# A change to a kernel

A Trainium2 kernel in Tile for eight cores. Each change is traced through the code before it is run; then its result is given, and at the end why.

## The reference

~~~python
import jax, jax.numpy as jnp
from jax import lax
import numpy as np
D_MODEL = 1024
BATCH = 1
SEQ = 256
DEPTH = 2
CHUNK = 64
D_MIX = D_MODEL
POOL_WINDOWS = (2, 4, 8, 16)
N_POOL_GROUPS = len(POOL_WINDOWS)
D_POOL = D_MIX // 4
POOL_GC = D_POOL // N_POOL_GROUPS
D_SGU = D_MIX // 2
SGU_HEADS = 4
SGU_HD = D_SGU // SGU_HEADS
SGU_BLOCK = 128
D_CONV = D_MIX - D_POOL - D_SGU
CONV_W = 3
D_IN = D_POOL + 2 * D_SGU + 3 * D_CONV
SPLITS = (D_POOL, D_POOL + D_SGU, D_POOL + 2 * D_SGU, D_POOL + 2 * D_SGU + D_CONV, D_POOL + 2 * D_SGU + 2 * D_CONV)
D_FF = (7 * D_MODEL) // 2
N_EXPERTS = 8
TOP_K = 2
N_DENSE = (DEPTH + 1) // 2
N_MOE = DEPTH // 2
EPS = 1e-6
kernel_name = "hybrid_pool_sgu_shortconv_moe"
def rmsnorm(x, g):
    xf = x.astype(jnp.float32)
    y = xf * lax.rsqrt(jnp.mean(xf * xf, axis=-1, keepdims=True) + EPS)
    return (y * g.astype(jnp.float32)).astype(x.dtype)
def layernorm(x, g, b):
    xf = x.astype(jnp.float32)
    mu = jnp.mean(xf, axis=-1, keepdims=True)
    var = jnp.mean(jnp.square(xf - mu), axis=-1, keepdims=True)
    y = (xf - mu) * lax.rsqrt(var + EPS)
    return (y * g.astype(jnp.float32) + b.astype(jnp.float32)).astype(x.dtype)
def swiglu(h, w_gate, w_up, w_down):
    return (jax.nn.silu(h @ w_gate) * (h @ w_up)) @ w_down
def pool_mixer(a, pool_w, pool_scale):
    bsz, seq, _ = a.shape
    af = a.astype(jnp.float32).reshape(bsz, seq, N_POOL_GROUPS, POOL_GC)
    cs = jnp.cumsum(af, axis=1)
    pos = jnp.arange(seq)
    outs = []
    for g, w in enumerate(POOL_WINDOWS):
        c = cs[:, :, g]
        c_prev = jnp.pad(c, ((0, 0), (w, 0), (0, 0)))[:, :seq]
        count = jnp.minimum(pos + 1, w).astype(jnp.float32)[None, :, None]
        outs.append((c - c_prev) / count - af[:, :, g])
    d = jnp.stack(outs, axis=2).astype(a.dtype)
    y = jnp.einsum("bsgc,gcd->bsgd", d, pool_w)
    return y.reshape(bsz, seq, D_POOL) * pool_scale
def sgu_mixer(u, v, ln_g, ln_b, w_s, b_s):
    bsz, seq, _ = u.shape
    n_blk = seq // SGU_BLOCK
    vn = layernorm(v, ln_g, ln_b).reshape(bsz, n_blk, SGU_BLOCK, SGU_HEADS, SGU_HD)
    cid = jnp.arange(SGU_BLOCK) // CHUNK
    mask = (cid[:, None] >= cid[None, :]).astype(w_s.dtype)
    mixed = jnp.einsum("hij,bnjhc->bnihc", w_s * mask, vn) + b_s.T[None, None, :, :, None]
    return u * mixed.reshape(bsz, seq, D_SGU)
def short_conv_mixer(gb, gc, xc, conv_w):
    z = gc * xc
    zc = lax.conv_general_dilated(
        z, conv_w[:, None, :], window_strides=(1,), padding=[(CONV_W - 1, 0)],
        dimension_numbers=("NWC", "WIO", "NWC"), feature_group_count=D_CONV)
    return gb * zc
def token_mixer(h, w_in, pool_w, pool_scale, sgu_ln_g, sgu_ln_b, sgu_w, sgu_b, conv_w, group_g, w_out):
    p = h @ w_in
    a, u, v, gb, gc, xc = jnp.split(p, list(SPLITS), axis=-1)
    y_a = pool_mixer(a, pool_w, pool_scale)
    y_b = sgu_mixer(u, v, sgu_ln_g, sgu_ln_b, sgu_w, sgu_b)
    y_c = short_conv_mixer(gb, gc, xc, conv_w)
    y = jnp.concatenate([
        rmsnorm(y_a, group_g[:D_POOL]),
        rmsnorm(y_b, group_g[D_POOL:D_POOL + D_SGU]),
        rmsnorm(y_c, group_g[D_POOL + D_SGU:]),
    ], axis=-1)
    return y @ w_out
def moe_ffn(h, router_w, router_b, w_gate, w_up, w_down):
    bsz, seq, d = h.shape
    t = h.reshape(bsz * seq, d)
    logits = t.astype(jnp.float32) @ router_w.astype(jnp.float32) + router_b.astype(jnp.float32)
    top_v, top_i = lax.top_k(logits, TOP_K)
    gates = jax.nn.softmax(top_v, axis=-1)
    combine = jnp.sum(jax.nn.one_hot(top_i, N_EXPERTS, dtype=jnp.float32) * gates[..., None], axis=1)
    out = jnp.zeros((bsz * seq, d), jnp.float32)
    for e in range(N_EXPERTS):
        y_e = swiglu(t, w_gate[e], w_up[e], w_down[e])
        out = out + combine[:, e:e + 1] * y_e.astype(jnp.float32)
    return out.astype(h.dtype).reshape(bsz, seq, d)
def setup_float32(seed: int = 0) -> dict:
    key = jax.random.key(0)
    ks = jax.random.split(key, 24)
    def nrm(k, shape, scale):
        return jax.random.normal(k, shape, jnp.float32) * scale
    return {
        "x": nrm(ks[0], (BATCH, SEQ, D_MODEL), 1.0),
        "norm1_g": 1.0 + nrm(ks[1], (DEPTH, D_MODEL), 0.05),
        "w_in": nrm(ks[2], (DEPTH, D_MODEL, D_IN), D_MODEL ** -0.5),
        "pool_w": nrm(ks[3], (DEPTH, N_POOL_GROUPS, POOL_GC, POOL_GC), POOL_GC ** -0.5),
        "pool_scale": 1.0 + nrm(ks[4], (DEPTH, D_POOL), 0.1),
        "sgu_ln_g": 1.0 + nrm(ks[5], (DEPTH, D_SGU), 0.05),
        "sgu_ln_b": nrm(ks[6], (DEPTH, D_SGU), 0.02),
        "sgu_w": nrm(ks[7], (DEPTH, SGU_HEADS, SGU_BLOCK, SGU_BLOCK), SGU_BLOCK ** -0.5),
        "sgu_b": 1.0 + nrm(ks[8], (DEPTH, SGU_HEADS, SGU_BLOCK), 0.05),
        "conv_w": nrm(ks[9], (DEPTH, CONV_W, D_CONV), CONV_W ** -0.5),
        "group_g": 1.0 + nrm(ks[10], (DEPTH, D_MIX), 0.05),
        "w_out": nrm(ks[11], (DEPTH, D_MIX, D_MODEL), D_MIX ** -0.5),
        "norm2_g": 1.0 + nrm(ks[12], (DEPTH, D_MODEL), 0.05),
        "ffn_w_gate": nrm(ks[13], (N_DENSE, D_MODEL, D_FF), D_MODEL ** -0.5),
        "ffn_w_up": nrm(ks[14], (N_DENSE, D_MODEL, D_FF), D_MODEL ** -0.5),
        "ffn_w_down": nrm(ks[15], (N_DENSE, D_FF, D_MODEL), D_FF ** -0.5),
        "router_w": nrm(ks[16], (N_MOE, D_MODEL, N_EXPERTS), D_MODEL ** -0.5),
        "router_b": nrm(ks[17], (N_MOE, N_EXPERTS), 0.01),
        "moe_w_gate": nrm(ks[18], (N_MOE, N_EXPERTS, D_MODEL, D_FF), D_MODEL ** -0.5),
        "moe_w_up": nrm(ks[19], (N_MOE, N_EXPERTS, D_MODEL, D_FF), D_MODEL ** -0.5),
        "moe_w_down": nrm(ks[20], (N_MOE, N_EXPERTS, D_FF, D_MODEL), D_FF ** -0.5),
        "final_g": 1.0 + nrm(ks[21], (D_MODEL,), 0.05),
    }
def reference_float32(x, norm1_g, w_in, pool_w, pool_scale, sgu_ln_g, sgu_ln_b, sgu_w, sgu_b, conv_w,
              group_g, w_out, norm2_g, ffn_w_gate, ffn_w_up, ffn_w_down, router_w, router_b,
              moe_w_gate, moe_w_up, moe_w_down, final_g):
    for l in range(DEPTH):
        h = rmsnorm(x, norm1_g[l])
        x = x + token_mixer(h, w_in[l], pool_w[l], pool_scale[l], sgu_ln_g[l], sgu_ln_b[l],
                            sgu_w[l], sgu_b[l], conv_w[l], group_g[l], w_out[l])
        h = rmsnorm(x, norm2_g[l])
        j = l // 2
        if l % 2 == 0:
            x = x + swiglu(h, ffn_w_gate[j], ffn_w_up[j], ffn_w_down[j])
        else:
            x = x + moe_ffn(h, router_w[j], router_b[j], moe_w_gate[j], moe_w_up[j], moe_w_down[j])
    return rmsnorm(x, final_g)
_drawn_inputs = setup_float32
def setup_float32(seed=0):
    import zlib
    import numpy as np
    out = dict(_drawn_inputs(seed))
    spreads = {}
    factors = {'sgu_ln_b': 3.386, 'router_b': 4.577}
    for name, (base, spread) in spreads.items():
        noise = np.random.default_rng([zlib.crc32(name.encode()), seed]).standard_normal(out[name].shape)
        drawn = base * np.exp(spread * noise) if base else spread * noise
        out[name] = __import__('jax').numpy.asarray(drawn.astype(out[name].dtype))
    for name, factor in factors.items():
        out[name] = (out[name] * factor).astype(out[name].dtype)
    return out
def setup_inputs():
    return {k: jnp.asarray(v).astype(jnp.bfloat16) for k, v in setup_float32(0).items()}
def reference(**inputs):
    out = reference_float32(**{k: v.astype(jnp.float32) for k, v in inputs.items()})
    return jax.tree.map(lambda v: v.astype(jnp.bfloat16), out)
~~~

## The kernel

This version passes the check below. Parts that the changes do not touch are left out, as marked.

~~~python
import contextlib
import numpy as np
import ml_dtypes
import concourse.bass as bass
from concourse import mybir
G = [list(range(8))]
BF = mybir.dt.bfloat16
F32 = mybir.dt.float32
U32 = mybir.dt.uint32
AF = mybir.ActivationFunctionType
OP = mybir.AluOpType
EPS = 1e-6
CAP = 88
DEPTH = 3
DEEP = 6
OVERFLOW = True
C8 = ("core_a", "core_b", "hbm")
C4 = ("core_a", "core_b")
def input_shard_spec():
    return {
        "pool_w": (None, C4, None, "hbm"),
        "pool_scale": (None, C8),
# ... lines 23 to 38 left out
def _tables():
    bf = ml_dtypes.bfloat16
    ident = np.eye(128, dtype=np.float32)
    ustrict = np.triu(np.ones((128, 128), np.float32), 1)
    ones = np.ones((128, 128), np.float32)
# ... lines 44 to 55 left out
    iota = np.tile(np.arange(CAP, dtype=np.float32)[None], (128, 1))
# ... lines 57 to 68 left out
def kernel(tc, ins, outs):
# ... lines 70 to 75 left out
    NCH = 7
    FC = 512
    NCB = 644 + CAP
    NR = (256 + CAP - 1) // CAP - 1
    state = {"bulk": [], "depth": DEPTH}
    def bulk(o, s):
        d = nc.sync.dma_start(out=o, in_=s)
        if len(state["bulk"]) >= state["depth"]:
            tc.add_manual_dep(d.ins, state["bulk"][-state["depth"]].ins.name,
                              mybir.DependencyInfo(mybir.DependencyClass.Sync, mybir.DependencyReason.DATA),
                              reason="pace")
        state["bulk"].append(d)
    with contextlib.ExitStack() as es:
        P = es.enter_context(tc.sbuf_pool(name="persist", bufs=1))
        PS = es.enter_context(tc.psum_pool(name="pps", bufs=1))
        cnt = [0]
        def ps(shape, dt=F32, tag="ps"):
            cnt[0] += 1
            return PS.tile(shape, dt, name=f"ps{cnt[0]}", tag=tag, bufs=4)
        def pt_(shape, dt, name):
            return P.tile(shape, dt, name=name)
        wg = [pt_([128, 8, FC], BF, f"wg{i}") for i in range(5)]
        wu = [pt_([128, 8, FC], BF, f"wu{i}") for i in range(5)]
# ... lines 99 to 101 left out
        wd = [pt_([128, 4, 1024], BF, f"wd{i}") for i in range(6)]
        def load_chunk(i, gu=True, dn=True):
            for (t, src) in ((wg[i], "moe_w_gate"), (wu[i], "moe_w_up")) if gu else ():
                v = ins[src][0, 0].rearrange("(k p) f -> p k f", p=128)
                for k in range(0, 8, 2):
                    bulk(t[:, k:k + 2, :], v[:, k:k + 2, i * FC:(i + 1) * FC])
            if not dn:
                return
            v = ins["moe_w_down"][0, 0].rearrange("(k p) f -> p k f", p=128)
            for k in range(4):
                bulk(wd[i][:, k:k + 1, :], v[:, i * 4 + k:i * 4 + k + 1, :])
        def carve(t, off, shape):
            n = int(np.prod(shape[1:]))
            v = t[:].rearrange("p a b -> p (a b)")[0:shape[0], off:off + n]
            if len(shape) == 3:
                v = v.rearrange("p (a b) -> p a b", a=shape[1])
            return v
        cb = pt_([128, 128], BF, "cb")
        cx = pt_([128, NCB - 128], BF, "cx")
        ident, ustrict, ones, ind3 = cb[:, 0:128], cx[:, 0:128], cx[:, 128:256], cx[:, 256:259]
        fi = pt_([128, 256 + CAP], F32, "fi")
        ind24, ind8, iota = fi[:, 0:128], fi[:, 128:256], fi[:, 256:256 + CAP]
        identf = pt_([128, 128], F32, "identf")
        bandt = pt_([128, 514], BF, "bandt")
        band = bandt[:, 0:512].rearrange("p (t i) -> p t i", t=2)
        pidt = pt_([128, 1], F32, "pidt")
        fgb = pt_([128, 128], BF, "fgb")
        rbb = pt_([128, 8], BF, "rbb")
        rw = pt_([128, 8], BF, "rw")
        icol = pt_([128, 1], BF, "icol")
        epst = pt_([128, 1], F32, "epst")
        warm = pt_([128, 1], F32, "warm")
        bufA = pt_([128, 8, 256], BF, "bufA")
        bufB = pt_([128, 8, 256], BF, "bufB")
        po = pt_([128, 8, 2, 128], BF, "po")
        lgr = pt_([128, 8, 2, 9], F32, "lgr")
        finss = pt_([128, 8, 2], F32, "finss")
        x3tok = pt_([128, 2, 128], F32, "x3tok")
        x3p = pt_([128, 256], F32, "x3p")
        R4 = "p r (t f) -> p r t f"
        yag = [bufA[:], bufA[:]]
        far = bufA[:]
        mo_recv = bufA[:].rearrange(R4, t=2)
        ob = bufA[:].rearrange("p r f -> p (r f)").rearrange("p (t d) -> p t d", t=2)
        xag = [bufB[:], bufB[:]]
        htok = bufB[:].rearrange(R4, t=2)
        fin = bufB[:].rearrange(R4, t=2)
        fs = po[:].rearrange("p r t f -> p r (t f)")
        pre = tc.sbuf_pool(name="pre", bufs=1)
        S = pre.__enter__()
        def sb(shape, dt, name, tag=None):
            return S.tile(shape, dt, name=name, tag=tag or name)
        W = [carve(wg[4], 0, [128, 8, 320]), carve(wd[4], 0, [128, 8, 320])]
        wo = [carve(wg[4], 2560, [128, 8, 128]), carve(wd[4], 2560, [128, 8, 128])]
        xt = carve(wu[4], 0, [128, 2, 1024])
        xT0 = carve(wu[4], 2048, [128, 8, 256])
        ffw = wgu5[:].rearrange("p a k f -> p (a k f)").rearrange("p (k f) -> p k f", k=8)
        fd = carve(wd[5], 0, [128, 4, 1024])
        rows = sb([40, 128], BF, "rows")
        nc.vector.memset(rows[:], 0.0)
        rowsg = sb([8, 128], BF, "rowsg")
        def load_win(l):
            w = ins["w_in"][l].rearrange("(k p) c -> p k c", p=128)
            nc.sync.dma_start(out=W[l][:, :, 160:224], in_=w[:, :, bass.ds(pid * 64 + 768, 64)])
            nc.sync.dma_start(out=W[l][:, :, 224:288], in_=w[:, :, bass.ds((pid // 2) * 64, 64)])
            nc.sync.dma_start(out=W[l][:, :, 96:128], in_=w[:, :, bass.ds(pid * 32 + 1536, 32)])
            nc.sync.dma_start(out=W[l][:, :, 128:160], in_=w[:, :, bass.ds(pid * 32 + 1792, 32)])
            nc.sync.dma_start(out=W[l][:, :, 64:96], in_=w[:, :, bass.ds(pid * 32 + 1280, 32)])
            nc.sync.dma_start(out=W[l][:, :, 0:64], in_=w[:, :, bass.ds(pid * 64 + 256, 64)])
        def load_wo(l):
            w = ins["w_out"][l]
            nc.sync.dma_start(out=wo[l][0:64, :, :], in_=w[256:768, :].rearrange("(r p) c -> p r c", p=64))
            nc.sync.dma_start(out=wo[l][64:96, :, :], in_=w[0:256, :].rearrange("(r p) c -> p r c", p=32))
            nc.sync.dma_start(out=wo[l][96:128, :, :], in_=w[768:1024, :].rearrange("(r p) c -> p r c", p=32))
# ... lines 176 to 200 left out
        load_wo(0)
        vg = ins["ffn_w_gate"][0].rearrange("(k p) f -> p k f", p=128)
        vu = ins["ffn_w_up"][0].rearrange("(k p) f -> p k f", p=128)
        for k in range(0, 8, 2):
            bulk(ffw[:, k:k + 2, 0:448], vg[:, k:k + 2, :])
            bulk(ffw[:, k:k + 2, 512:896], vu[:, k:k + 2, 0:384])
        bulk(ffw[:, :, 448:512], vu[:, :, 384:448])
        for k in range(3):
            bulk(fd[:, k, :], ins["ffn_w_down"][0, k * 128:(k + 1) * 128, :])
        bulk(fd[0:64, 3, :], ins["ffn_w_down"][0, 384:448, :])
        load_win(1)
        load_wo(1)
        nc.gpsimd.dma_start(out=fgb[:], in_=ins["final_g"][:].partition_broadcast(128))
        nc.gpsimd.dma_start(out=rbb[:], in_=ins["router_b"][0].partition_broadcast(128))
        nc.gpsimd.dma_start(out=rw[:], in_=ins["router_w"][0])
        for i in range(4):
            load_chunk(i)
        vst = [sb([128, 8, 2, 6], F32, f"vst{l}") for l in range(2)]
        yss = [sb([24, 256], F32, f"yss{l}") for l in range(2)]
        xss = [sb([8, 256], F32, f"xss{i}") for i in range(2)]
        nc.vector.memset(icol[:], 1.0 / 1024)
        nc.vector.memset(epst[:], EPS)
        es.callback(lambda: coll.__exit__(None, None, None))
        shared = [t[:] for t in vst + yss + xss + [bufA, bufB, lgr, finss]]
        coll = tc.collective(replica_groups=G, shared_outs=shared, sems=16)
        cc = coll.__enter__()
        semi = iter(cc.sems)
        def bcast(dst, src, pat, kind="repeat"):
            s = next(semi)
            inc = cc.remote_dma_broadcast_einops(dst, src, remote_sem=s, **{kind: pat})
            cc.wait_inc(s, inc, acquire=[dst])
        def dep(a, b):
            tc.add_manual_dep(a.ins, b.ins.name, mybir.DependencyInfo(mybir.DependencyClass.NoSync, mybir.DependencyReason.SCHED_ONLY), reason="table order")
        def in_order(mark):
            last = {}
            for i in nc.cur_bb.bb.instructions[mark:]:
                if i.engine not in (mybir.EngineType.PE, mybir.EngineType.DVE, mybir.EngineType.Activation):
                    continue
                if i.engine in last:
                    tc.add_manual_dep(i, last[i.engine].name, mybir.DependencyInfo(mybir.DependencyClass.NoSync, mybir.DependencyReason.SCHED_ONLY), reason="program order")
                last[i.engine] = i
        tab = {"use": [], "ld": None}
        def A(*a, **k):
            i = nc.scalar.activation(*a, **k)
            if tab["ld"] is not None:
                dep(i, tab["ld"])
            tab["use"].append(i)
            return i
        def table(name):
            ld = nc.scalar.preload_act_table_set(name)
            for u in tab["use"]:
                dep(ld, u)
            tab["use"] = []
            tab["ld"] = ld
        RSQ = "abs_reciprocal_sqrt_and_small"
        SILU = "silu_and_others"
        table(RSQ)
        def rsqrt(dst, src):
            return A(dst, src, AF.Abs_reciprocal_sqrt, bias=epst[0:src.shape[0], 0:1])
        def scratch():
            cnt[0] += 1
            return ps([128, 256], tag="pd")
        kw = [None]
        def keepwarm(n, src, lhs=None):
            for _ in range(n):
                m = nc.tensor.matmul(kw[0][:, 0:src.shape[-1]], cb[0:src.shape[0], 0:128] if lhs is None else lhs, src, start=True, stop=True)
            return m
# ... lines 268 to 292 left out
        def square(t):
            nc.scalar.activation(junk, xt[:, t, :], AF.Square, scale=1.0 / 32, accum_out=ss0[:, t:t + 1])
# ... lines 295 to 307 left out
        def norm0():
            for t in range(2):
                nc.vector.tensor_scalar(out=dg[:, t, :], in0=ident, scalar1=r0[:, t:t + 1], scalar2=None, op0=OP.mult)
            nc.vector.tensor_tensor(out=ms0[:], in0=r0[:], in1=r0[:], op=OP.mult)
            return r0, ms0, rb0
        def between0():
            pb0 = ps([128, 256])
            for t in range(2):
                nc.tensor.matmul(pb0[:, t * 128:(t + 1) * 128], onesf[:], dg[:, t, :], start=True, stop=True)
            nc.vector.tensor_copy(rb0[:], pb0[:])
            ptr = ps([128, 40], BF)
            nc.tensor.transpose(ptr[:], rows[:], ident[0:40, 0:40])
            nc.vector.tensor_copy(cols[:], ptr[:])
            nc.gpsimd.tensor_tensor(out=dgw[64:96, :, :], in0=ident[64:96, 64:96].unsqueeze(1).broadcast_to([32, 6, 32]), in1=cols[64:96, 15:21].unsqueeze(2).broadcast_to([32, 6, 32]), op=OP.mult)
        WT = []
        def prep(l):
            pt = ps([128, 128], BF)
            nc.tensor.transpose(pt[:], sguw[:, l, :], ident)
            wt = sb([128, 128], BF, f"wt{l}")
            nc.vector.memset(wt[64:128, 0:64], 0.0)
            nc.scalar.copy(wt[0:64, :], pt[0:64, :])
            nc.scalar.copy(wt[64:128, 64:128], pt[64:128, 64:128])
            WT.append(wt)
        def mixer(l, xT, norm, xres, feed=None, between=None):
            pav_ = ps([128, 2, 128], tag="pd")
            pav = [pav_[:, t, :] for t in range(2)]
            def av(k):
                for t in range(2):
                    nc.tensor.matmul(pav[t], xT[:, k, t * 128:(t + 1) * 128], W[l][:, k, 160:288], start=(k == 0 and t == 0), stop=(k == 7 and t == 1))
# ... lines 337 to 353 left out
            pT1 = ps([128, 256], tag="pd")
            pT2 = ps([128, 256], tag="pd")
# ... lines 356 to 413 left out
            yT = sb([128, 256], BF, f"yT{l}", tag="yT")
# ... lines 415 to 434 left out
        def gather_x(i, xn, gcol):
            xb = sb([128, 256], BF, f"xb{i}", tag="xb")
            nc.vector.tensor_scalar(out=xb[:], in0=xn[:], scalar1=gcol, scalar2=None, op0=OP.mult)
            bcast(xag[i], xb[:], "R p f -> S p R f")
            sq = sb([128, 256], BF, f"sq{i}", tag="sq")
            nc.scalar.activation(sq[:], xn[:], AF.Square)
            xs = sb([128, 256], F32, f"xs{i}")
            nc.scalar.copy(xs[:], xn[:])
            p1 = ps([1, 256])
            nc.tensor.matmul(p1[:], ones[:, 0:1], sq[:], start=True, stop=True)
            s1 = sb([1, 256], F32, f"s1{i}", tag="row")
            nc.vector.tensor_copy(s1[:], p1[:])
            bcast(xss[i][:], s1[:], "R p f -> S (R p) f")
            keepwarm(13, xb[:])
            def norm():
                rt = mt = None
                if i == 1:
                    pmt = ps([128, 2])
                    for t in range(2):
                        pm_i = nc.tensor.matmul(pmt[:, t:t + 1], xss[1][:, t * 128:(t + 1) * 128], ind8[0:8, 0:1], start=True, stop=True)
                    rt = sb([128, 2], F32, "rt2")
                    rsqrt(rt[:], pmt[:])
                    mt = sb([128, 2], F32, "ms2")
                    nc.vector.tensor_tensor(out=mt[:], in0=rt[:], in1=rt[:], op=OP.mult)
                pb = ps([128, 256])
                pb_i = nc.tensor.matmul(pb[:], ind8[0:8, :], xss[i][:], start=True, stop=True)
                if i == 1:
                    dep(pb_i, pm_i)
                rb = sb([128, 256], F32, f"rb{i}", tag="rb")
                rsqrt(rb[:], pb[:])
                return rt, mt, rb
            return norm, xs
        x1 = mixer(0, xT0, norm0, xres, feed, between0)
        load_chunk(4, dn=False)
        norm1, x1s = gather_x(0, x1, gs[0])
        act = sb([128, 4, 256], BF, "act")
        pdn = [ps([128, 2, 256], tag="pd") for m in range(4)]
        def ffn_down(f):
            n = 128 if f < 3 else 64
            for m in range(8):
                nc.tensor.matmul(pdn[m // 2][:, m % 2, :], fd[0:n, f, m * 128:(m + 1) * 128], act[0:n, f, :], start=(f == 0 and m % 2 == 0), stop=(f == 3 and m % 2 == 1))
        for f in range(4):
            n = 128 if f < 3 else 64
            pg = ps([128, 256])
            for k in range(8):
                lhs = ffw[:, k, f * 128:f * 128 + 128]
                nc.tensor.matmul(pg[:], lhs, xag[0][:, k, :], start=(k == 0), stop=(k == 7))
            if f == 0:
                _, _, rb1 = norm1()
                table(SILU)
            if f < 3:
                pu = ps([128, 256])
                for k in range(8):
                    nc.tensor.matmul(pu[:], ffw[:, k, 512 + f * 128:640 + f * 128], xag[0][:, k, :], start=(k == 0), stop=(k == 7))
                u_in, r_in = pu[:], rb1[:]
            else:
                u_in, r_in = pg[64:128, :], rb1[64:128, :]
            tg = sb([128, 256], F32, f"tg{f}", tag=f"t{1 + f % 2}")
            nc.vector.tensor_tensor(out=tg[0:n, :], in0=pg[0:n, :], in1=rb1[0:n, :], op=OP.mult)
            A(tg[0:n, :], tg[0:n, :], AF.Silu)
            tu = sb([128, 256], F32, f"tu{f}", tag=f"t{3 + f % 2}")
            nc.vector.tensor_tensor(out=tu[0:n, :], in0=u_in, in1=r_in, op=OP.mult)
            nc.vector.tensor_tensor(out=act[0:n, f, :], in0=tg[0:n, :], in1=tu[0:n, :], op=OP.mult)
            if f > 0:
                ffn_down(f - 1)
        ffn_down(3)
        for m in range(4):
            if m % 2 == 0:
                nc.vector.tensor_copy(fs[:, 2 * m:2 * m + 2, :], pdn[m][:])
            else:
                nc.scalar.copy(fs[:, 2 * m:2 * m + 2, :], pdn[m][:])
        bcast(far, fs, "R p S f -> S p R f", kind="rearrange")
        state["depth"] = DEEP
        load_chunk(5)
        table(RSQ)
        kw[0] = scratch()
        keepwarm(8, fs[:, 7, :])
        prep(1)
        psum_r = ps([128, 256])
        nc.tensor.matmul(psum_r[:], identf[:], x1s[:], start=True, stop=False)
        for r in range(8):
            nc.tensor.matmul(psum_r[:], ident, far[:, r, :], start=False, stop=(r == 7))
        norm2, x2s = gather_x(1, psum_r, gs[2])
        x3 = mixer(1, xag[1], norm2, x2s)
        load_chunk(4, gu=False)
        xb = sb([128, 256], BF, "xb3", tag="xb")
        nc.vector.tensor_scalar(out=xb[:], in0=x3[:], scalar1=gs[1], scalar2=None, op0=OP.mult)
        sq = sb([128, 256], BF, "sq3", tag="sq")
        nc.scalar.activation(sq[:], x3[:], AF.Square)
        pl = ps([128, 2, 9])
        pt = ps([128, 2, 128], BF)
        for t in range(2):
            nc.tensor.matmul(pl[:, t, 0:8], xb[:, t * 128:(t + 1) * 128], rw[:], start=True, stop=True)
        for t in range(2):
            nc.tensor.matmul(pl[:, t, 8:9], sq[:, t * 128:(t + 1) * 128], icol[:], start=True, stop=True)
        for t in range(2):
            nc.tensor.transpose(pt[:, t, :], xb[:, t * 128:(t + 1) * 128], ident)
# ... lines 532 to 538 left out
        in_order(mark)
        def pf(shape, name, dt=F32):
            return pt_(shape, dt, name)
        lsum = pf([128, 2, 9], "lsum")
# ... lines 543 to 548 left out
        mi = pf([128, 2, 8], "mi", U32)
# ... lines 550 to 553 left out
        sel = pf([128, 2, 2], "sel")
        nc.vector.tensor_scalar(out=sel[:], in0=mi[:, :, 0:2], scalar1=pidt[:], scalar2=None, op0=OP.is_equal)
        mkb = pf([128, 2], "mkb", BF)
        nc.vector.tensor_tensor(out=mkb[:], in0=sel[:, :, 0], in1=sel[:, :, 1], op=OP.add)
        ppos = ps([128, 3])
        nc.tensor.matmul(ppos[:, 0:1], ustrict, mkb[:, 0:1], start=True, stop=True)
        nc.tensor.matmul(ppos[:, 1:2], ones, mkb[:, 0:1], start=True, stop=False)
        nc.tensor.matmul(ppos[:, 1:2], ustrict, mkb[:, 1:2], start=False, stop=True)
        nc.tensor.matmul(ppos[:, 2:3], ones, mkb[:, 0:1], start=True, stop=False)
        nc.tensor.matmul(ppos[:, 2:3], ones, mkb[:, 1:2], start=False, stop=True)
        mr = pf([128, 2], "mr")
        nc.vector.tensor_tensor(out=mr[:], in0=mkb[:], in1=rt[:], op=OP.mult)
        pos = pf([128, 3], "pos")
        nc.vector.tensor_copy(pos[:], ppos[:])
        gate = pf([128, 2, 2], "gate")
        wt_ = pf([128, 2], "wt_")
        cnti = pf([128, 1], "cnti", mybir.dt.int32)
        def gates(after):
            for j in range(2):
                dep(nc.vector.tensor_tensor(out=gate[:, :, j], in0=m8[:, :, j], in1=m8[:, :, 1 - j], op=OP.subtract), after)
            A(gate[:], gate[:], AF.Tanh, scale=0.5)
            nc.vector.tensor_scalar(out=gate[:], in0=gate[:], scalar1=0.5, scalar2=0.5, op0=OP.mult, op1=OP.add)
            nc.vector.tensor_tensor(out=gate[:], in0=gate[:], in1=sel[:], op=OP.mult)
            nc.vector.tensor_tensor(out=wt_[:], in0=gate[:, :, 0], in1=gate[:, :, 1], op=OP.add)
            dep(nc.vector.tensor_copy(cnti[:], pos[:, 2:3]), after)
            px = ps([128, 2, 128], tag="pd")
            for t in range(2):
                nc.tensor.transpose(px[:, t, :], x3p[:, t * 128:(t + 1) * 128], identf[:])
            nc.scalar.copy(x3tok[:], px[:])
        pre.__exit__(None, None, None)
        L = es.enter_context(tc.sbuf_pool(name="late", bufs=1, reuse_waits="tile"))
        wg.append(L.tile([128, 8, FC], BF, name="wg6"))
        wu.append(L.tile([128, 8, FC], BF, name="wu6"))
        wd.append(L.tile([128, 4, 1024], BF, name="wd6"))
        load_chunk(6)
        M = L
        def moe_round(first):
            ssel = M.tile([128, 2, CAP], BF, name="ssel", bufs=1)
            swt = M.tile([128, 2, CAP], BF, name="swt", bufs=1)
            for t in range(2):
                ss_i = nc.vector.tensor_scalar(out=ssel[:, t, :], in0=iota, scalar1=pos[:, t:t + 1], scalar2=mr[:, t:t + 1], op0=OP.is_equal, op1=OP.mult)
            hsel = M.tile([128, 8, CAP], BF, name="hsel", bufs=1)
            for q in range(2):
                pgt = ps([128, 4, CAP], tag="pd")
                for kk in range(4):
                    for t in range(2):
                        nc.tensor.matmul(pgt[:, kk, :], htok[:, q * 4 + kk, t, :], ssel[:, t, :], start=(t == 0), stop=(t == 1))
                if q == 0:
                    nc.vector.tensor_copy(hsel[:, 0:4, :], pgt[:])
                else:
                    nc.scalar.copy(hsel[:, 4:8, :], pgt[:])
            if first:
                gates(ss_i)
            for t in range(2):
                nc.vector.tensor_scalar(out=swt[:, t, :], in0=iota, scalar1=pos[:, t:t + 1], scalar2=wt_[:, t:t + 1], op0=OP.is_equal, op1=OP.mult)
            swT = M.tile([CAP, 2, 128], BF, name="swT", bufs=1)
            py = []
            acts = {}
            def down(i):
                for f, m in ([(f, m) for f in range(4) for m in range(8)] if i < NCH - 1 else
                             [(f, h * 4 + m) for h in range(2) for f in range(4) for m in range(4)]):
                    if True:
                        nc.tensor.matmul(py[m // 4][:, m % 4, :], wd[i][:, f, m * 128:(m + 1) * 128], acts[i][:, f, :],
                                         start=(i == 0 and f == 0 and m % 4 == 0), stop=(i == NCH - 1 and f == 3 and m % 4 == 3))
            for i in range(NCH):
                pg = ps([128, 4, CAP])
                pu = ps([128, 4, CAP])
                for f in range(4):
                    for k in range(8):
                        nc.tensor.matmul(pg[:, f, :], wg[i][:, k, f * 128:(f + 1) * 128], hsel[:, k, :], start=(k == 0), stop=(k == 7))
                for f in range(4):
                    for k in range(8):
                        nc.tensor.matmul(pu[:, f, :], wu[i][:, k, f * 128:(f + 1) * 128], hsel[:, k, :], start=(k == 0), stop=(k == 7))
                sg = M.tile([128, 4, CAP], BF, name="sg", bufs=2)
                A(sg[:], pg[:], AF.Silu)
                a = M.tile([128, 4, CAP], BF, name="a", bufs=2)
                for hh in range(2):
                    nc.vector.tensor_tensor(out=a[:, hh * 2:hh * 2 + 2, :], in0=sg[:, hh * 2:hh * 2 + 2, :], in1=pu[:, hh * 2:hh * 2 + 2, :], op=OP.mult)
                acts[i] = a
                if i == 0:
                    pst = ps([CAP, 2, 128], BF, tag="pd")
                    for t in range(2):
                        nc.tensor.transpose(pst[:, t, :], swt[:, t, :], ident)
                    nc.vector.tensor_copy(swT[:], pst[:])
                    py += [ps([128, 4, CAP], tag="pd") for h in range(2)]
                if i > 0:
                    down(i - 1)
            down(NCH - 1)
            yT_ = M.tile([128, 8, CAP], BF, name="yT_", bufs=1)
            nc.vector.tensor_copy(yT_[:, 0:4, :], py[0][:])
            nc.scalar.copy(yT_[:, 4:8, :], py[1][:])
            yb = M.tile([CAP, 1024], BF, name="yb", bufs=1)
            for h in range(2):
                pyt = ps([CAP, 512], BF, tag="pd")
                for m in range(4):
                    nc.tensor.transpose(pyt[:, m * 128:(m + 1) * 128], yT_[:, h * 4 + m, :], ident)
                if h == 0:
                    nc.vector.tensor_copy(yb[:, 0:512], pyt[:])
                else:
                    nc.scalar.copy(yb[:, 512:1024], pyt[:])
            for h in range(2):
                for t in range(2):
                    pc = ps([128, 4, 128])
                    nc.tensor.matmul(pc[:].rearrange("p a b -> p (a b)"), swT[:, t, :], yb[:, h * 512:(h + 1) * 512], start=True, stop=True)
                    dst = po[:, h * 4:(h + 1) * 4, t, :]
                    if not first:
                        nc.vector.tensor_tensor(out=dst, in0=dst, in1=pc[:], op=OP.add)
                    elif t == 0:
                        nc.vector.tensor_copy(dst, pc[:])
                    else:
                        nc.scalar.copy(dst, pc[:])
        moe_round(True)
        if OVERFLOW:
            count = nc.values_load(cnti[0:1, 0:1], min_val=0, max_val=256)
            with tc.If(count > CAP):
                with tc.For_i(0, NR):
                    nc.vector.tensor_scalar(out=pos[:, 0:2], in0=pos[:, 0:2], scalar1=-float(CAP), scalar2=None, op0=OP.add)
                    moe_round(False)
        tab["use"], tab["ld"] = [nc.scalar.copy(warm[:], po[:, 7, 1, 0:1])], None
        table(RSQ)
        bcast(mo_recv, po[:], "R p S t f -> S p R t f", kind="rearrange")
        pr = ps([128, 256])
        for r in range(8):
            nc.tensor.matmul(pr[:], ident, mo_recv[:, r, :, :].rearrange("p t f -> p (t f)"), start=(r == 0), stop=(r == 7))
        x4 = M.tile([128, 2, 128], F32, name="x4")
        nc.vector.tensor_tensor(out=x4[:].rearrange("p t f -> p (t f)"), in0=pr[:], in1=x3tok[:].rearrange("p t f -> p (t f)"), op=OP.add)
        x4g = M.tile([128, 2, 128], BF, name="x4g")
        nc.vector.tensor_tensor(out=x4g[:], in0=x4[:], in1=fgb[:].unsqueeze(1).broadcast_to([128, 2, 128]), op=OP.mult)
        bcast(fin, x4g[:], "R p t f -> S p R t f")
        ss4 = M.tile([128, 2], F32, name="ss4")
        j4 = M.tile([128, 2, 128], F32, name="j4")
        for t in range(2):
            nc.scalar.activation(j4[:, t, :], x4[:, t, :], AF.Square, scale=1.0 / 32, accum_out=ss4[:, t:t + 1])
        bcast(finss[:], ss4[:], "R p t -> S p R t")
        fs_ = M.tile([128, 2], F32, name="fs_")
        nc.vector.tensor_reduce(out=fs_[:], in_=finss[:].rearrange("p r t -> p t r"), axis=mybir.AxisListType.X, op=OP.add)
        rsqrt(fs_[:], fs_[:])
        obv = [ob[:, t, :].rearrange("p (r f) -> p r f", r=8) for t in range(2)]
        nc.vector.tensor_scalar(out=obv[0], in0=fin[:, :, 0, :], scalar1=fs_[:, 0:1], scalar2=None, op0=OP.mult)
        nc.scalar.activation(obv[1][:, 0:5, :], fin[:, 0:5, 1, :], AF.Copy, scale=fs_[:, 1:2])
        nc.vector.tensor_scalar(out=obv[1][:, 5:8, :], in0=fin[:, 5:8, 1, :], scalar1=fs_[:, 1:2], scalar2=None, op0=OP.mult)
        for t in range(2):
            (nc.sync if t == 0 else nc.scalar).dma_start(out=out[0, t * 128:(t + 1) * 128, :], in_=ob[:, t, :])
~~~

## The check

Each version is built for the chip and then run in the instruction-level simulator with its race detector on. The run must end, and the outputs must be finite and agree with the reference within bounds. A version can fail by a data race, a semaphore race, a deadlock, NaN or inf, wrong values, a read of memory that it has not written, or a refusal by the build. The simulator fills memory that was never written with NaN and refuses most reads of bytes that still belong to an earlier tile. Tile gives a tile its slot at its first write; tiles of one tag take their slots in the order in which the code first writes them, while other ready work may be reordered; a deadlock over slots is found when the kernel is built.

## Change 1, to the kernel above

~~~diff
--- before.py
+++ after.py
@@ -132,20 +132,20 @@
         epst = pt_([128, 1], F32, "epst")
         warm = pt_([128, 1], F32, "warm")
         bufA = pt_([128, 8, 256], BF, "bufA")
-        bufB = pt_([128, 8, 256], BF, "bufB")
+        bufB = pt_([128, 8, 260], BF, "bufB")
+        yrv = pt_([CAP, 8, 128], BF, "yrv")
         po = pt_([128, 8, 2, 128], BF, "po")
         lgr = pt_([128, 8, 2, 9], F32, "lgr")
-        finss = pt_([128, 8, 2], F32, "finss")
-        x3tok = pt_([128, 2, 128], F32, "x3tok")
         x3p = pt_([128, 256], F32, "x3p")
         R4 = "p r (t f) -> p r t f"
         yag = [bufA[:], bufA[:]]
         far = bufA[:]
         mo_recv = bufA[:].rearrange(R4, t=2)
         ob = bufA[:].rearrange("p r f -> p (r f)").rearrange("p (t d) -> p t d", t=2)
-        xag = [bufB[:], bufB[:]]
-        htok = bufB[:].rearrange(R4, t=2)
-        fin = bufB[:].rearrange(R4, t=2)
+        xag = [bufB[:, :, 0:256], bufB[:, :, 0:256]]
+        htok = bufB[:, :, 0:256].rearrange(R4, t=2)
+        fin = bufB[:, :, 0:256].rearrange(R4, t=2)
+        finss = bufB[:, :, 256:260].bitcast(F32)
         fs = po[:].rearrange("p r t f -> p r (t f)")
         pre = tc.sbuf_pool(name="pre", bufs=1)
         S = pre.__enter__()
@@ -221,7 +221,7 @@
         nc.vector.memset(icol[:], 1.0 / 1024)
         nc.vector.memset(epst[:], EPS)
         es.callback(lambda: coll.__exit__(None, None, None))
-        shared = [t[:] for t in vst + yss + xss + [bufA, bufB, lgr, finss]]
+        shared = [t[:] for t in vst + yss + xss + [bufA, bufB, yrv, lgr]]
         coll = tc.collective(replica_groups=G, shared_outs=shared, sems=16)
         cc = coll.__enter__()
         semi = iter(cc.sems)
@@ -465,6 +465,7 @@
                 return rt, mt, rb
             return norm, xs
         x1 = mixer(0, xT0, norm0, xres, feed, between0)
+        state["depth"] = DEEP
         load_chunk(4, dn=False)
         norm1, x1s = gather_x(0, x1, gs[0])
         act = sb([128, 4, 256], BF, "act")
@@ -504,7 +505,6 @@
             else:
                 nc.scalar.copy(fs[:, 2 * m:2 * m + 2, :], pdn[m][:])
         bcast(far, fs, "R p S f -> S p R f", kind="rearrange")
-        state["depth"] = DEEP
         load_chunk(5)
         table(RSQ)
         kw[0] = scratch()
@@ -573,13 +573,28 @@
                 dep(nc.vector.tensor_tensor(out=gate[:, :, j], in0=m8[:, :, j], in1=m8[:, :, 1 - j], op=OP.subtract), after)
             A(gate[:], gate[:], AF.Tanh, scale=0.5)
             nc.vector.tensor_scalar(out=gate[:], in0=gate[:], scalar1=0.5, scalar2=0.5, op0=OP.mult, op1=OP.add)
+            dep(nc.vector.tensor_copy(cnti[:], pos[:, 2:3]), after)
+            mif = pf([128, 2, 2], "mif")
+            dep(nc.vector.tensor_copy(mif[:], mi[:, :, 0:2]), after)
+            oh = pf([128, 2, 2, 8], "oh")
+            ohw = pf([128, 2, 2, 8], "ohw")
+            for j in range(2):
+                for t in range(2):
+                    nc.vector.tensor_scalar(out=oh[:, j, t, :], in0=iota[:, 0:8], scalar1=mif[:, t, j:j + 1], scalar2=None, op0=OP.is_equal)
+                    nc.vector.tensor_scalar(out=ohw[:, j, t, :], in0=oh[:, j, t, :], scalar1=gate[:, t, j:j + 1], scalar2=None, op0=OP.mult)
+            mk8 = pf([128, 2, 8], "mk8", BF)
+            nc.vector.tensor_tensor(out=mk8[:], in0=oh[:, 0], in1=oh[:, 1], op=OP.add)
+            nc.vector.tensor_tensor(out=wt8[:], in0=ohw[:, 0], in1=ohw[:, 1], op=OP.add)
+            pp8 = ps([128, 2, 8])
+            nc.tensor.matmul(pp8[:, 0, :], ustrict, mk8[:, 0, :], start=True, stop=True)
+            nc.tensor.matmul(pp8[:, 1, :], ones, mk8[:, 0, :], start=True, stop=False)
+            nc.tensor.matmul(pp8[:, 1, :], ustrict, mk8[:, 1, :], start=False, stop=True)
+            nc.vector.tensor_copy(pos8[:], pp8[:])
             nc.vector.tensor_tensor(out=gate[:], in0=gate[:], in1=sel[:], op=OP.mult)
             nc.vector.tensor_tensor(out=wt_[:], in0=gate[:, :, 0], in1=gate[:, :, 1], op=OP.add)
-            dep(nc.vector.tensor_copy(cnti[:], pos[:, 2:3]), after)
-            px = ps([128, 2, 128], tag="pd")
-            for t in range(2):
-                nc.tensor.transpose(px[:, t, :], x3p[:, t * 128:(t + 1) * 128], identf[:])
-            nc.scalar.copy(x3tok[:], px[:])
+        pos8 = pf([128, 2, 8], "pos8")
+        wt8 = pf([128, 2, 8], "wt8")
+        nc.gpsimd.memset(po[:], 0.0)
         pre.__exit__(None, None, None)
         L = es.enter_context(tc.sbuf_pool(name="late", bufs=1, reuse_waits="tile"))
         wg.append(L.tile([128, 8, FC], BF, name="wg6"))
@@ -587,14 +602,15 @@
         wd.append(L.tile([128, 4, 1024], BF, name="wd6"))
         load_chunk(6)
         M = L
-        def moe_round(first):
-            ssel = M.tile([128, 2, CAP], BF, name="ssel", bufs=1)
-            swt = M.tile([128, 2, CAP], BF, name="swt", bufs=1)
+        last_sg = [None]
+        sw8T = M.tile([CAP, 8, 2, 128], BF, name="sw8T")
+        def select(tag, after=None):
+            ssel = M.tile([128, 2, CAP], BF, name="ssel" + tag, tag="ssel", bufs=1)
             for t in range(2):
                 ss_i = nc.vector.tensor_scalar(out=ssel[:, t, :], in0=iota, scalar1=pos[:, t:t + 1], scalar2=mr[:, t:t + 1], op0=OP.is_equal, op1=OP.mult)
-            hsel = M.tile([128, 8, CAP], BF, name="hsel", bufs=1)
+            hsel = M.tile([128, 8, CAP], BF, name="hsel" + tag, bufs=1)
             for q in range(2):
-                pgt = ps([128, 4, CAP], tag="pd")
+                pgt = ps([128, 4, CAP])
                 for kk in range(4):
                     for t in range(2):
                         nc.tensor.matmul(pgt[:, kk, :], htok[:, q * 4 + kk, t, :], ssel[:, t, :], start=(t == 0), stop=(t == 1))
@@ -602,91 +618,122 @@
                     nc.vector.tensor_copy(hsel[:, 0:4, :], pgt[:])
                 else:
                     nc.scalar.copy(hsel[:, 4:8, :], pgt[:])
-            if first:
-                gates(ss_i)
-            for t in range(2):
-                nc.vector.tensor_scalar(out=swt[:, t, :], in0=iota, scalar1=pos[:, t:t + 1], scalar2=wt_[:, t:t + 1], op0=OP.is_equal, op1=OP.mult)
-            swT = M.tile([CAP, 2, 128], BF, name="swT", bufs=1)
-            py = []
-            acts = {}
-            def down(i):
-                for f, m in ([(f, m) for f in range(4) for m in range(8)] if i < NCH - 1 else
-                             [(f, h * 4 + m) for h in range(2) for f in range(4) for m in range(4)]):
-                    if True:
-                        nc.tensor.matmul(py[m // 4][:, m % 4, :], wd[i][:, f, m * 128:(m + 1) * 128], acts[i][:, f, :],
-                                         start=(i == 0 and f == 0 and m % 4 == 0), stop=(i == NCH - 1 and f == 3 and m % 4 == 3))
-            for i in range(NCH):
-                pg = ps([128, 4, CAP])
-                pu = ps([128, 4, CAP])
-                for f in range(4):
-                    for k in range(8):
-                        nc.tensor.matmul(pg[:, f, :], wg[i][:, k, f * 128:(f + 1) * 128], hsel[:, k, :], start=(k == 0), stop=(k == 7))
-                for f in range(4):
-                    for k in range(8):
-                        nc.tensor.matmul(pu[:, f, :], wu[i][:, k, f * 128:(f + 1) * 128], hsel[:, k, :], start=(k == 0), stop=(k == 7))
-                sg = M.tile([128, 4, CAP], BF, name="sg", bufs=2)
-                A(sg[:], pg[:], AF.Silu)
-                a = M.tile([128, 4, CAP], BF, name="a", bufs=2)
-                for hh in range(2):
-                    nc.vector.tensor_tensor(out=a[:, hh * 2:hh * 2 + 2, :], in0=sg[:, hh * 2:hh * 2 + 2, :], in1=pu[:, hh * 2:hh * 2 + 2, :], op=OP.mult)
-                acts[i] = a
-                if i == 0:
-                    pst = ps([CAP, 2, 128], BF, tag="pd")
-                    for t in range(2):
-                        nc.tensor.transpose(pst[:, t, :], swt[:, t, :], ident)
-                    nc.vector.tensor_copy(swT[:], pst[:])
-                    py += [ps([128, 4, CAP], tag="pd") for h in range(2)]
-                if i > 0:
-                    down(i - 1)
-            down(NCH - 1)
-            yT_ = M.tile([128, 8, CAP], BF, name="yT_", bufs=1)
+            if after is not None:
+                after(ss_i)
+            return hsel
+        def hidden(i, hsel):
+            pg = ps([128, 4, CAP])
+            pu = ps([128, 4, CAP])
+            for f in range(4):
+                for k in range(8):
+                    nc.tensor.matmul(pg[:, f, :], wg[i][:, k, f * 128:(f + 1) * 128], hsel[:, k, :], start=(k == 0), stop=(k == 7))
+            for f in range(4):
+                for k in range(8):
+                    nc.tensor.matmul(pu[:, f, :], wu[i][:, k, f * 128:(f + 1) * 128], hsel[:, k, :], start=(k == 0), stop=(k == 7))
+            sg = M.tile([128, 4, CAP], BF, name="sg", bufs=2)
+            last_sg[0] = A(sg[:], pg[:], AF.Silu)
+            a = M.tile([128, 4, CAP], BF, name="a", bufs=2)
+            for hh in range(2):
+                nc.vector.tensor_tensor(out=a[:, hh * 2:hh * 2 + 2, :], in0=sg[:, hh * 2:hh * 2 + 2, :], in1=pu[:, hh * 2:hh * 2 + 2, :], op=OP.mult)
+            return a
+        def down(i, a, py, first, last):
+            for f in range(4):
+                for m in range(8):
+                    nc.tensor.matmul(py[m // 4][:, m % 4, :], wd[i][:, f, m * 128:(m + 1) * 128], a[:, f, :],
+                                     start=(first and f == 0 and m % 4 == 0), stop=(last and f == 3 and m % 4 == 3))
+        def y_copy(tag, py):
+            yT_ = M.tile([128, 8, CAP], BF, name="yT" + tag, bufs=1)
             nc.vector.tensor_copy(yT_[:, 0:4, :], py[0][:])
             nc.scalar.copy(yT_[:, 4:8, :], py[1][:])
-            yb = M.tile([CAP, 1024], BF, name="yb", bufs=1)
+            return yT_
+        def combine_weights(e):
+            swt = M.tile([128, 2, CAP], BF, name="swt", bufs=2)
+            for t in range(2):
+                nc.vector.tensor_scalar(out=swt[:, t, :], in0=iota, scalar1=pos8[:, t, e:e + 1], scalar2=wt8[:, t, e:e + 1], op0=OP.is_equal, op1=OP.mult)
+            pst = ps([CAP, 2, 128], BF)
+            for t in range(2):
+                nc.tensor.transpose(pst[:, t, :], swt[:, t, :], ident)
+            nc.scalar.copy(sw8T[:, e], pst[:])
+        hsel = select("", gates)
+        py = None
+        acts = {}
+        for i in range(NCH - 1):
+            acts[i] = hidden(i, hsel)
+            if i == 0:
+                py = [ps([128, 4, CAP], tag="pd") for h in range(2)]
+            else:
+                down(i - 1, acts[i - 1], py, i == 1, False)
+            if 1 <= i <= 4:
+                combine_weights(2 * i - 2)
+                combine_weights(2 * i - 1)
+        down(NCH - 2, acts[NCH - 2], py, False, True)
+        yT_ = y_copy("", py)
+        def overflow_round():
+            nc.vector.tensor_scalar(out=pos[:, 0:2], in0=pos[:, 0:2], scalar1=-float(CAP), scalar2=None, op0=OP.add)
+            hso = select("o")
+            swt = M.tile([128, 2, CAP], BF, name="swto", tag="swt", bufs=2)
+            for t in range(2):
+                nc.vector.tensor_scalar(out=swt[:, t, :], in0=iota, scalar1=pos[:, t:t + 1], scalar2=wt_[:, t:t + 1], op0=OP.is_equal, op1=OP.mult)
+            pst = ps([CAP, 2, 128], BF)
+            for t in range(2):
+                nc.tensor.transpose(pst[:, t, :], swt[:, t, :], ident)
+            swT = M.tile([CAP, 2, 128], BF, name="swT", bufs=1)
+            nc.vector.tensor_copy(swT[:], pst[:])
+            pyo = [ps([128, 4, CAP], tag="pd") for h in range(2)]
+            for i in range(NCH):
+                down(i, hidden(i, hso), pyo, i == 0, i == NCH - 1)
+            yTo = y_copy("o", pyo)
+            ybo = M.tile([CAP, 1024], BF, name="ybo", tag="yb", bufs=1)
             for h in range(2):
-                pyt = ps([CAP, 512], BF, tag="pd")
+                pyt = ps([CAP, 512], BF)
                 for m in range(4):
-                    nc.tensor.transpose(pyt[:, m * 128:(m + 1) * 128], yT_[:, h * 4 + m, :], ident)
-                if h == 0:
-                    nc.vector.tensor_copy(yb[:, 0:512], pyt[:])
-                else:
-                    nc.scalar.copy(yb[:, 512:1024], pyt[:])
+                    nc.tensor.transpose(pyt[:, m * 128:(m + 1) * 128], yTo[:, h * 4 + m, :], ident)
+                nc.scalar.copy(ybo[:, h * 512:(h + 1) * 512], pyt[:])
             for h in range(2):
                 for t in range(2):
                     pc = ps([128, 4, 128])
-                    nc.tensor.matmul(pc[:].rearrange("p a b -> p (a b)"), swT[:, t, :], yb[:, h * 512:(h + 1) * 512], start=True, stop=True)
+                    nc.tensor.matmul(pc[:].rearrange("p a b -> p (a b)"), swT[:, t, :], ybo[:, h * 512:(h + 1) * 512], start=True, stop=True)
                     dst = po[:, h * 4:(h + 1) * 4, t, :]
-                    if not first:
-                        nc.vector.tensor_tensor(out=dst, in0=dst, in1=pc[:], op=OP.add)
-                    elif t == 0:
-                        nc.vector.tensor_copy(dst, pc[:])
-                    else:
-                        nc.scalar.copy(dst, pc[:])
-        moe_round(True)
+                    nc.vector.tensor_tensor(out=dst, in0=dst, in1=pc[:], op=OP.add)
         if OVERFLOW:
             count = nc.values_load(cnti[0:1, 0:1], min_val=0, max_val=256)
             with tc.If(count > CAP):
                 with tc.For_i(0, NR):
-                    nc.vector.tensor_scalar(out=pos[:, 0:2], in0=pos[:, 0:2], scalar1=-float(CAP), scalar2=None, op0=OP.add)
-                    moe_round(False)
-        tab["use"], tab["ld"] = [nc.scalar.copy(warm[:], po[:, 7, 1, 0:1])], None
+                    overflow_round()
+        L6 = NCH - 1
+        a6 = hidden(L6, hsel)
+        po_src = po[:]
+        py2 = [ps([CAP, 512], tag="pd") for h in range(2)]
+        for h in range(2):
+            for m in range(4):
+                nc.tensor.matmul(py2[h][:, m * 128:(m + 1) * 128], yT_[:, h * 4 + m, :], ident, start=(m == 0), stop=False)
+        for f in range(4):
+            for h in range(2):
+                nc.tensor.matmul(py2[h][:], a6[:, f, :], wd[L6][:, f, h * 512:(h + 1) * 512], start=False, stop=(f == 3))
+        bcast(mo_recv, po_src, "R p S t f -> S p R t f", kind="rearrange")
+        tc.add_manual_dep(cc.last_trigger.ins, last_sg[0].ins.name, mybir.DependencyInfo(mybir.DependencyClass.Sync, mybir.DependencyReason.DATA), reason="after the weights")
+        yb = M.tile([CAP, 1024], BF, name="yb", bufs=1)
+        nc.vector.tensor_copy(yb[:, 0:512], py2[0][:])
+        cp_i = nc.scalar.copy(yb[:, 512:1024], py2[1][:])
+        bcast(yrv[:], yb[:].rearrange("p (S f) -> p S f", S=8), "R p S f -> S p R f", kind="rearrange")
+        tab["use"], tab["ld"] = [cp_i], None
         table(RSQ)
-        bcast(mo_recv, po[:], "R p S t f -> S p R t f", kind="rearrange")
-        pr = ps([128, 256])
+        px4 = ps([128, 2, 128])
+        for t in range(2):
+            nc.tensor.matmul(px4[:, t, :], x3p[:, t * 128:(t + 1) * 128], identf[:], start=(t == 0), stop=False)
         for r in range(8):
-            nc.tensor.matmul(pr[:], ident, mo_recv[:, r, :, :].rearrange("p t f -> p (t f)"), start=(r == 0), stop=(r == 7))
-        x4 = M.tile([128, 2, 128], F32, name="x4")
-        nc.vector.tensor_tensor(out=x4[:].rearrange("p t f -> p (t f)"), in0=pr[:], in1=x3tok[:].rearrange("p t f -> p (t f)"), op=OP.add)
-        x4g = M.tile([128, 2, 128], BF, name="x4g")
-        nc.vector.tensor_tensor(out=x4g[:], in0=x4[:], in1=fgb[:].unsqueeze(1).broadcast_to([128, 2, 128]), op=OP.mult)
-        bcast(fin, x4g[:], "R p t f -> S p R t f")
-        ss4 = M.tile([128, 2], F32, name="ss4")
+            nc.tensor.matmul(px4[:].rearrange("p t f -> p (t f)"), ident, mo_recv[:, r, :, :].rearrange("p t f -> p (t f)"), start=False, stop=False)
+        for t in range(2):
+            for e in range(8):
+                nc.tensor.matmul(px4[:, t, :], sw8T[:, e, t, :], yrv[:, e, :], start=False, stop=(t == 1 and e == 7))
+        x4g = M.tile([128, 260], BF, name="x4g")
         j4 = M.tile([128, 2, 128], F32, name="j4")
         for t in range(2):
-            nc.scalar.activation(j4[:, t, :], x4[:, t, :], AF.Square, scale=1.0 / 32, accum_out=ss4[:, t:t + 1])
-        bcast(finss[:], ss4[:], "R p t -> S p R t")
+            nc.scalar.activation(j4[:, t, :], px4[:, t, :], AF.Square, scale=1.0 / 32, accum_out=x4g[:, 256 + 2 * t:258 + 2 * t].bitcast(F32))
+        nc.vector.tensor_tensor(out=x4g[:, 0:256].rearrange("p (t f) -> p t f", t=2), in0=px4[:], in1=fgb[:].unsqueeze(1).broadcast_to([128, 2, 128]), op=OP.mult)
+        bcast(bufB[:], x4g[:], "R p f -> S p R f")
         fs_ = M.tile([128, 2], F32, name="fs_")
-        nc.vector.tensor_reduce(out=fs_[:], in_=finss[:].rearrange("p r t -> p t r"), axis=mybir.AxisListType.X, op=OP.add)
+        nc.vector.tensor_reduce(out=fs_[:], in_=finss.rearrange("p r t -> p t r"), axis=mybir.AxisListType.X, op=OP.add)
         rsqrt(fs_[:], fs_[:])
         obv = [ob[:, t, :].rearrange("p (r f) -> p r f", r=8) for t in range(2)]
         nc.vector.tensor_scalar(out=obv[0], in0=fin[:, :, 0, :], scalar1=fs_[:, 0:1], scalar2=None, op0=OP.mult)
~~~

### Trace

1. The diff, hunk by hunk.
   - Persist tiles: `bufB` grows to `[128, 8, 260]`, `yrv` `[CAP, 8, 128]` is new, and `finss` becomes a float32 view of `bufB` columns 256:260. `x3tok` goes.
   - `shared` gains `yrv` and loses `finss`.
   - `state["depth"] = DEEP` moves before `load_chunk(4, dn=False)`.
   - `gates` adds `mif`, `oh`, `ohw`, `mk8`, PSUM `pp8` (tag "ps"), `pos8` and `wt8`. The x3 transpose goes, and `po` is zeroed by gpsimd.
   - `moe_round` splits into `select`, `hidden`, `down`, `y_copy`, `combine_weights` and `overflow_round`. Chunk 6 runs after the `If`.
   - Tail: `po` and `yb` are sent separately, the sums meet in `px4`, and one final broadcast fills `bufB`.

2. Views of `bufB`. A row is 260 bf16 = 520 bytes. Columns 256:260 start at byte 512 of each row, so row r starts its tail at 520r+512, a multiple of 4. Four bf16 give two float32, so `finss` is `[128, 8, 2]`. `xag`, `htok` and `fin` slice 0:256 before the rearrange, so `(t f)` remains 2 by 128. The shapes agree.

3. Depth. `bulk` only adds a dependency on an earlier load: from the sixth back instead of the third. Buffer hazards on `wg[4]` and `wu[4]`, which hold `W[0]`, `wo[0]`, `xt` and `xT0`, come from tile tracking of the carved views and not from pacing. This closes.

4. Does `gates` use its names in order? `pos8` and `wt8` are bound before `select("", gates)` calls it. `mif[:, t, j:j+1]` comes from `mi[:, :, 0:2]`, float32 against `iota[:, 0:8]` = 0..7. `ohw` reads `gate` after the 0.5/0.5 affine and before `gate` is multiplied by `sel`, so it holds the plain two-way softmax weight. `wt8[t, e]` is zero for an unchosen expert.

5. `pp8`: the first matmul starts and finishes columns 0:8. The second starts columns 8:16, which clears the bank's bits but not its data, as the Trainium skill's PSUM page states. The third finds the bits of 8:16 set and adds. Columns 0:8 are not accumulated again. For t=1 the position is all of block 0 plus the strict prefix of block 1, the same formula as `ppos`.

6. PSUM slots. Tags "ps" and "pd" hold four banks each. "ps" order: `pgt`, `pgt`, `pp8`, `pg`, `pu`, next `pg`, `pu`, then two `pst`, and so on. `pp8` needs only DVE results from `mi`; none needs a later "ps" tile. "pd" holds two `py` until `y_copy`, then two `pyo` in the loop, then two `py2`. A `[CAP, 512]` float32 tile is 2048 bytes, exactly one bank. No cycle is found.

7. SBUF slots across the `If`. Could `hselo` wait for `hsel`, which `hidden(L6, hsel)` reads after the block? `pt_` calls `P.tile(shape, dt, name=name)` with no tag and bufs=1 while all its tiles coexist, so the default tag follows the name; `hsel` and `hselo` are distinct, as are `yT` and `yTo`. `ssel`, `swt` and `yb` share a tag, but their earlier tiles have no later reader. `a` has two slots: a4 and a5 are consumed by `down` before the `If`, and in the loop each `down(i, ...)` directly follows its `hidden`. This closes.

8. Space, with 32-byte padding. Weights: 40960+40960+16384+49152 = 147456, taking `wgu5` as 16384 from the `ffw` view. Other printed persist tiles: 256+1216+1376+512+1056+32+256+160+4096+4160+2048+4096+576+1024 = 20864. Printed `pf` tiles total about 830, leaving out the partly hidden ones, perhaps 400 more. Late: 24576 + 352+4096+2816+1408+1408+704+2816+512+2048+544+1024+32 = 42336. The total is near 211900 of about 208 KiB. It fits, by about 1 KiB; the hidden lines stop an exact figure. The pre pool's total cannot be formed; beneath it persist grows by about 1.4 KiB.

9. Chunk loop. i=0: `hidden(0)`, then `py` is allocated. i=1: `down(0)` with start at f=0, m=0 and m=4, one per bank; other columns find clear bits and overwrite, later f add. `combine_weights(0)` and `(1)`. i=4: experts 6 and 7. i=5: `down(4)`. Afterwards `down(5)` stops. All eight slices of `sw8T` are written.

10. Chunk 6. `matmul(py2[h][:, m*128..], yT_[:, h*4+m, :], ident)` gives the transpose, `[CAP, 128]`. m=0 starts, m=1..3 overwrite on clear bits, then `a6[:, f, :]` against `wd[6][:, f, h*512..]` adds over all 512 columns. The orientation is tokens by model columns, so `yb` is the full expert output, 7·512 = 3584 hidden units.

11. Overflow. NR = 343//88 − 1 = 2. Each trip lowers `pos` by 88 and adds all seven chunks into `po`, which was zeroed first. `pos8` is untouched, so `sw8T` covers positions 0..87 only, and the two parts are disjoint. `po`'s memset follows the `far` send and the `fs` reads through tile tracking; gpsimd writes SBUF there, which is legal.

12. Combination. `px4` t=0 starts; t=1 finds clear bits and overwrites. Eight `mo_recv` matmuls then add, and sixteen `sw8T[:, e, t, :]` by `yrv[:, e, :]` add. Empty slots of `yb` are zeros because `hsel` is zero there. The match e = sending rank rests on `pidt` from partly hidden lines; `sel` against `pidt` already names the expert by core. `x3p` is float32 with `identf`, giving tokens by features.

13. Remote writes. May a peer's final write to `bufB` meet this core's `htok` reads? The peer must first have received this core's `yb`, which follows `a6` and `yT_`, both from `hsel`; overflow reads of `htok` sit in the `If` before `a6`'s matmuls on PE, whose matmuls complete in order. `yrv` has no earlier user. A peer's write to `bufA` needs its logits exchange, which follows this core's mixer 1 (partly hidden). All cores send `po` before needing anyone's `yb`, so there is no circular wait. The semaphore count stays the same: one broadcast is removed, one is added.

14. The manual edge: `last_sg[0]` was reset by `hidden(L6)` after the `If`, so it names the chunk 6 Silu in the same block. It precedes the trigger. `tab["use"]` is reset to `cp_i`, so no reference into the loop survives.

15. Tail operands. `accum_out` is `x4g[:, 256+2t:258+2t].bitcast(F32)`, one aligned float32 at byte 512+4t. DVE reads one PSUM input, `px4`, and writes columns 0:256. All 260 columns are written before the send, and the copy moves raw bits. Could the low half of a float32 look like a bf16 NaN? It can, but no arithmetic reads those columns as bf16; `tensor_reduce` reads `finss` as float32 after `bcast(bufB[:], ...)` acquires the whole tile. ACT and DVE both read `px4`'s bank; same-bank pairs are serialized.

16. Forecast: no certain fault is found. The remaining risks are the thin SBUF margin and the float32 sums carried in a bf16 broadcast. The riskiest new access is the peer write over `bufB`, closed by the chain through `bcast(yrv[:], yb[:]...)`. The version is expected to pass.

Verdict before the run: it passes the check (chance of passing: 77 in 100).

### Result

The version produced NaN or inf.

~~~text
concourse.bass_interp.WorkerFailure: Worker process crashed during simulation: 1 (exit code 1), 4 (exit code 1), 5 (exit code 1), 6 (exit code 1), 8 (exit code 1)
Worker 1 raised bass_rust.NonfiniteError: x4g_2622 has 1 nan elements, 0.0030048076923076925%
(The other workers' errors are in this exception's `raised`, and on stderr.)
~~~

## Trying a fix

Worker 1 reports one NaN in `x4g`: 0.0030048% is 1 of 128·260 = 33280 bf16 elements. Workers 4, 5, 6 and 8 also failed; their messages are not shown. `accum_out=x4g[:, 256 + 2 * t:258 + 2 * t].bitcast(F32)` puts float32 sums into a bf16 tile that `bcast(bufB[:], x4g[:], ...)` reads as bf16. The low half of a float32 is nearly arbitrary, and 254 of 65536 patterns are bf16 NaN. With 256 sums that is about one per core, and some core in eight free of it is unsurprising. Step 15 raised this and closed it wrongly. The repair sends real bf16 numbers. Each sum becomes its bf16 rounding plus the bf16 remainder, which keeps the single broadcast and nearly all the precision. No other printed broadcast source holds bitcast data.

~~~diff
--- before.py
+++ after.py
@@ -146,5 +146,5 @@
         htok = bufB[:, :, 0:256].rearrange(R4, t=2)
         fin = bufB[:, :, 0:256].rearrange(R4, t=2)
-        finss = bufB[:, :, 256:260].bitcast(F32)
+        finss = bufB[:, :, 256:260]
         fs = po[:].rearrange("p r t f -> p r (t f)")
         pre = tc.sbuf_pool(name="pre", bufs=1)
@@ -729,11 +729,14 @@
         x4g = M.tile([128, 260], BF, name="x4g")
         j4 = M.tile([128, 2, 128], F32, name="j4")
+        fs_ = M.tile([128, 4], F32, name="fs_")
         for t in range(2):
-            nc.scalar.activation(j4[:, t, :], px4[:, t, :], AF.Square, scale=1.0 / 32, accum_out=x4g[:, 256 + 2 * t:258 + 2 * t].bitcast(F32))
+            nc.scalar.activation(j4[:, t, :], px4[:, t, :], AF.Square, scale=1.0 / 32, accum_out=fs_[:, t:t + 1])
+        nc.vector.tensor_copy(x4g[:, 256:258], fs_[:, 0:2])
+        nc.vector.tensor_tensor(out=x4g[:, 258:260], in0=fs_[:, 0:2], in1=x4g[:, 256:258], op=OP.subtract)
         nc.vector.tensor_tensor(out=x4g[:, 0:256].rearrange("p (t f) -> p t f", t=2), in0=px4[:], in1=fgb[:].unsqueeze(1).broadcast_to([128, 2, 128]), op=OP.mult)
         bcast(bufB[:], x4g[:], "R p f -> S p R f")
-        fs_ = M.tile([128, 2], F32, name="fs_")
-        nc.vector.tensor_reduce(out=fs_[:], in_=finss.rearrange("p r t -> p t r"), axis=mybir.AxisListType.X, op=OP.add)
-        rsqrt(fs_[:], fs_[:])
+        nc.vector.tensor_reduce(out=fs_[:], in_=finss.rearrange("p r c -> p c r"), axis=mybir.AxisListType.X, op=OP.add)
+        nc.vector.tensor_tensor(out=fs_[:, 0:2], in0=fs_[:, 0:2], in1=fs_[:, 2:4], op=OP.add)
+        rsqrt(fs_[:, 0:2], fs_[:, 0:2])
         obv = [ob[:, t, :].rearrange("p (r f) -> p r f", r=8) for t in range(2)]
         nc.vector.tensor_scalar(out=obv[0], in0=fin[:, :, 0, :], scalar1=fs_[:, 0:1], scalar2=None, op0=OP.mult)
~~~

Every one of the 260 columns now holds a finite bf16 value. The receiver reduces four columns over eight cores in float32 and adds the remainders to the rounded parts, so the scale keeps about 16 bits. `fs_` grows from 8 to 16 bytes per partition, still within 32-byte padding, so space is unchanged. Tile orders its reuse. The remaining risk is a race or wrong value in the tail that the early stop hid; the trace's ordering arguments make that moderate. Chance of passing: 86 in 100.

The patched version passed the check.

The run confirms that real bf16 columns end the NaN and that the rest of the tail passes; it was a simulator run, not one on a chip. The patch cures the fault that the simulator reports, since the sent values are themselves finite as bf16. "nearly all the precision" is too strong: rounded part plus remainder keep about 16 of float32's 24 significant bits. It also adds two small DVE steps before the send and one after it. Restoring separate float32 `ss4` and `finss` with their own broadcast would remove the mismatch too, but it was not run; it takes one semaphore more than the kernel before the change used, and the left-out lines decide whether `sems=16` leaves one free.

## Why change 1 failed

The rule that decides the case is that the simulator tests the operand of a send such as this one for NaN in the dtype of the access, over everything the operand covers. It comes from the message, read with the declaration of `x4g` as `BF`, and not from a skill page. The message names only the tile; that the send raised it follows from the count, because 1 of 33280 covers all 260 columns and the send is the one printed access over all of them.

Before the change the sums stood in `ss4`, a float32 tile with a broadcast of its own into the float32 `finss`, so contents and dtype agreed.

On a chip the send copies bytes and `finss` is read back as float32, so only the checker objects.

The trace in hindsight. Step 15 went wrong. It asked "Could the low half of a float32 look like a bf16 NaN? It can", then closed with "no arithmetic reads those columns as bf16". That assumed, unchecked, that only arithmetic operands are tested. The stated check lists "NaN or inf" among the failures without limiting it to arithmetic operands, and `x4g` is handed whole to `bcast` with no bitcast.

The missing count was easy: 256 sums on each of eight cores is 2048 lower halves, so about eight NaN patterns are expected in all. At least one is nearly certain for random low bits. Step 16 listed "the float32 sums carried in a bf16 broadcast" as a remaining risk, yet ranked the peer write over `bufB` as the riskiest access and forecast a pass.

The patched version left the memory layout and the order of the sends as they were and passed, so the fit in step 8 and the ordering in step 13 hold in the simulator; the exact total of step 8 is not shown.

To carry over. When float32 values are packed into a bf16 tile to share one broadcast, check the dtype of every access that covers the packed columns, copies and sends included, and count how many lower halves could read as a bf16 NaN.
